# A change to a kernel

A Trainium2 kernel in Tile. Each change is traced through the code before it is run; then its result is given, and at the end why.

## The inputs

From the reference program:

~~~python
D_MODEL = 1024
BATCH = 1
SEQ = 1024
DEPTH = 1
N_ATT_HEADS = 8
HEAD_DIM = 64
ATT_WIDTH = N_ATT_HEADS * HEAD_DIM
Q_BLOCK = 128
CONV_WIDTH = 512
CONV_K = 3
N_GROUPS = 4
EXPERTS_PER_GROUP = 4
N_EXPERTS = N_GROUPS * EXPERTS_PER_GROUP
TOP_K_IN_GROUP = 2
D_EXPERT = 256
PLE_DIM = 256
EPS = 1e-6
NEG_INF = -1e30
PROJ_SIZES = (ATT_WIDTH, ATT_WIDTH, ATT_WIDTH, N_ATT_HEADS,
              CONV_WIDTH, CONV_WIDTH, CONV_WIDTH, D_MODEL, D_MODEL)
PROJ_WIDTH = 3 * ATT_WIDTH + N_ATT_HEADS + 3 * CONV_WIDTH + 2 * D_MODEL
kernel_name = "hybrid_fox_shortconv_hmoe_block"
_drawn_inputs = setup_inputs
def setup_inputs(seed: int = 0) -> dict:
    key = jax.random.key(seed)
    ks = jax.random.split(key, 24)
    L, D = DEPTH, D_MODEL
    f32 = jnp.float32
    def nrm(k, shape, scale):
        return jax.random.normal(k, shape, f32) * scale
    def gain(k, shape):
        return 1.0 + 0.05 * jax.random.normal(k, shape, f32)
    return {
        "x": nrm(ks[0], (BATCH, SEQ, D), 1.0),
        "p": nrm(ks[1], (DEPTH, BATCH, SEQ, PLE_DIM), 1.0),
        "attn_norm_g": gain(ks[2], (L, D)),
        "w_in": nrm(ks[3], (L, D, PROJ_WIDTH), D ** -0.5),
        "b_f": 1.0 + 3.0 * jax.random.uniform(ks[4], (L, N_ATT_HEADS), f32),
        "q_norm_g": gain(ks[5], (L, HEAD_DIM)),
        "k_norm_g": gain(ks[6], (L, HEAD_DIM)),
        "conv_w": nrm(ks[7], (L, CONV_K, CONV_WIDTH), CONV_K ** -0.5),
        "w_out_att": nrm(ks[8], (L, ATT_WIDTH, D), ATT_WIDTH ** -0.5),
        "w_out_conv": nrm(ks[9], (L, CONV_WIDTH, D), CONV_WIDTH ** -0.5),
        "w_o": nrm(ks[10], (L, D, D), D ** -0.5),
        "ffn_norm_g": gain(ks[11], (L, D)),
        "w_rg": nrm(ks[12], (L, D, N_GROUPS), D ** -0.5),
        "b_rg": nrm(ks[13], (L, N_GROUPS), 0.01),
        "w_re": nrm(ks[14], (L, D, N_EXPERTS), D ** -0.5),
        "b_re": nrm(ks[15], (L, N_EXPERTS), 0.01),
        "w_gate": nrm(ks[16], (L, N_EXPERTS, D, D_EXPERT), D ** -0.5),
        "w_up": nrm(ks[17], (L, N_EXPERTS, D, D_EXPERT), D ** -0.5),
        "w_down": nrm(ks[18], (L, N_EXPERTS, D_EXPERT, D), D_EXPERT ** -0.5),
        "ple_norm_g": gain(ks[19], (L, D)),
        "w_pg": nrm(ks[20], (L, D, D), D ** -0.5),
        "w_ple": nrm(ks[21], (L, PLE_DIM, D), PLE_DIM ** -0.5),
    }
def setup_inputs(seed=0):
    import zlib
    import numpy as np
    out = dict(_drawn_inputs(seed))
    spreads = {}
    factors = {'q_norm_g': 4.421, 'k_norm_g': 4.69, 'b_rg': 7.815, 'b_re': 7.338, 'ple_norm_g': 6.962}
    for name, (base, spread) in spreads.items():
        noise = np.random.default_rng([zlib.crc32(name.encode()), seed]).standard_normal(out[name].shape)
        drawn = base * np.exp(spread * noise) if base else spread * noise
        out[name] = __import__('jax').numpy.asarray(drawn.astype(out[name].dtype))
    for name, factor in factors.items():
        out[name] = (out[name] * factor).astype(out[name].dtype)
    return out
~~~

## The kernel

This version passes the check below. Parts that the changes do not touch are left out, as marked.

~~~python
import itertools
from contextlib import ExitStack
import concourse.bass as bass
import concourse.tile as tile
from concourse import mybir
from concourse.bass import ds
from concourse._compat import with_exitstack
F32 = mybir.dt.float32
F32R = mybir.dt.float32r
BF = mybir.dt.bfloat16
FP16 = mybir.dt.float16
I32 = mybir.dt.int32
AF = mybir.ActivationFunctionType
ALU = mybir.AluOpType
AX = mybir.AxisListType
PSUM = bass.MemoryType.PSUM
S = 1024
D = 1024
NT = 8
H = 8
DH = 64
PAIRS = 4
E = 16
C = 176
EPS = 1e-6
WARM = 64
WOJ = (1, 1, 1, 1, 1, 1, 1, 1)
WOEP = (1, 4, 7)
EA = 1
WRAW = 10
OVR = 2
NPL = 3
NPW = 4
FIRST = ('AhB0l1aC23hlDhblx',)
OVE = 8
NQ = 6
NG = 1
NR = 6
GR = ([0, 1], [2], [3])
B0 = C + 64
LAST = 'kAkBaokCDbpkopkkkk'
LEAD = 8
FO = 5
XEV = (0, 1, 0, 1)
XS = 16.0
QS = 4.0
KS = 16.0
GS = 4096.0
HS = 256.0
PS = XS * HS
GPOOL = [6, 7]
POB = 4
MASK = 60000.0
QNB = 2
@with_exitstack
def trunk_layer(ctx: ExitStack, tc: tile.TileContext, x, wq0, wq, wc, wgb, wga, wA, wB, wo, wr,
                we, wpg, wple, pT, vecs, gains, out):
    nc = tc.nc
    def f(ap):
        return ap.bitcast(F32)
    def pool(stack, name, bufs=1, **kw):
        return stack.enter_context(tc.tile_pool(name=name, bufs=bufs, reuse_waits="tile", **kw))
# ... lines 63 to 67 left out
    h2_d = tc.dram_tile([S, 2 * D], FP16, name="h2d")
    mark_d = tc.dram_tile([1, 1], F32, name="mark")
    pl_d = tc.dram_tile([S, D], F32, name="pld")
    JB = C // 128
# ... lines 72 to 75 left out
    vt = const.tile([128, 64], F32, name="vt")
    nc.sync.dma_start(vt, vecs)
    identF = const.tile([128, 128], F32, name="identF")
# ... lines 79 to 81 left out
    identB = const.tile([128, 128], BF, name="identB")
# ... lines 83 to 85 left out
    identH = const.tile([128, 128], FP16, name="identH")
    nc.gpsimd.memset(identH, 1.0)
    nc.gpsimd.affine_select(identH, identH, pattern=[[1, 128]], compare_op=ALU.is_equal, fill=0.0,
                            base=0, channel_multiplier=-1)
    mh = const.tile([128, 1], F32, name="mh")
    nc.vector.memset(mh, -0.5)
    def rsqrt(dst, src, n, parts, bias=EPS, eng=nc.vector):
        eng.tensor_scalar(dst, src, 1.0 / n, bias, op0=ALU.mult, op1=ALU.add)
        nc.gpsimd.tensor_tensor(dst, dst, mh.to_broadcast(parts), op=ALU.pow)
    def split(hi, lo, src, lo_eng=None, scale=None):
        if scale is not None:
            nc.scalar.activation(hi, src, AF.Copy, scale=scale)
            nc.vector.scalar_tensor_tensor(lo, src, scale, hi, op0=ALU.mult, op1=ALU.subtract)
            return
        nc.scalar.activation(hi, src, AF.Copy)
        (lo_eng or nc.vector).tensor_tensor(lo, src, f(hi), op=ALU.subtract)
    def mm3(acc, whi, wlo, xhi, xlo, k, nk):
        nc.tensor.matmul(acc, lhsT=whi, rhs=xhi, start=k == 0, stop=False)
        nc.tensor.matmul(acc, lhsT=whi, rhs=xlo, start=False, stop=False)
        nc.tensor.matmul(acc, lhsT=wlo, rhs=xhi, start=False, stop=k == nk - 1)
    def bank(tag, bufs):
        return ps.tile([128, 512], F32, name=tag, tag=tag, bufs=bufs)
    def acc_bank():
        return bank("acc", 2)
    def tr_bank():
        return bank("tr", 2)
    def s_bank():
        return bank("s", 3)
    def o_bank():
        return bank("o", 1)
    def row_norm(work, xt, gb, ht, xg=None, grow=1.0):
        junk = [s_bank(), s_bank()]
        ss = work.tile([128, 4], F32, name="rn_ss", bufs=2)
# ... lines 119 to 130 left out
    def transpose_split(src, hi, lo, scale=None):
        for g in range(2):
            tr = tr_bank()
            for c in range(4):
                nc.tensor.transpose(tr[:, c * 128:(c + 1) * 128],
                                    src[:, (4 * g + c) * 128:(4 * g + c + 1) * 128], identF)
            t3 = tr.rearrange("p (c t) -> p c t", c=4)
            split(hi[:, 4 * g:4 * g + 4], lo[:, 4 * g:4 * g + 4], t3, scale=scale)
    hstack = ExitStack()
    hp = pool(hstack, "hT")
    hTh = hp.tile([128, 8, S], FP16, name="hTh")
    hTl = hp.tile([128, 8, S], FP16, name="hTl")
    bmh = hp.tile([128, 4, S], FP16, name="bmh")
    bml = hp.tile([128, 4, S], FP16, name="bml")
    astack = ExitStack()
    ap_ = pool(astack, "att", side="right")
    gA = ap_.tile([128, D], F32, name="base", bufs=3)
    cs = ap_.tile([8, S], F32, name="cs")
    mask = ap_.tile([128, 128], FP16, name="mask")
# ... lines 150 to 152 left out
    identM = ap_.tile([128, 128], FP16, name="identM")
    nc.gpsimd.tensor_scalar(identM, identH, MASK, 0.0, op0=ALU.mult, op1=ALU.add)
    gqk = ap_.tile([128, 4, DH], F32, name="gqk")
    def tokens_load(t):
        xt = ap_.tile([128, D], F32, name="P", bufs=4)
        nc.sync.dma_start(xt, x[t * 128:(t + 1) * 128, :])
        return xt
    def tokens_in(t, xt=None):
        if xt is None:
            xt = tokens_load(t)
        if t in GPOOL:
            nc.gpsimd.tensor_tensor(xg := ap_.tile([128, D], F32, name="base", bufs=3), xt, gA, op=ALU.mult)
            row_norm(ap_, xt, None, xg, xg)
            xt = xg
        else:
            row_norm(ap_, xt, gA, xt)
        transpose_split(xt, hTh[:, :, t * 128:(t + 1) * 128], hTl[:, :, t * 128:(t + 1) * 128], XS)
    def wq_raw(p, k):
        if p == 0 and k > 2:
            raw = (ap_.tile([128, S], F32, name="hl", bufs=2) if k < 5 else
                   ap_.tile([128, 2 * S], F32, name="pTr", bufs=3))[:, :392]
        else:
            raw = ap_.tile([128, 392], F32, name="wraw", bufs=3)
        if p == 0:
            nc.sync.dma_start(raw, wq0[:, k, :])
        else:
            nc.gpsimd.dma_start(raw[:, :384], wq[p - 1, :, k, :])
        return raw
    def load_wq(p, raws=None):
        w = 392 if p == 0 else 384
        ws = []
        for k in range(8):
# ... lines 185 to 188 left out
            wh = ap_.tile([128, 392], FP16, name="wqh", bufs=9)
            wl = ap_.tile([128, 392], FP16, name="wql", bufs=9)
# ... lines 191 to 193 left out
    def project(p, t, w, ws, V, fz, KQ):
# ... lines 195 to 203 left out
        sq = ap_.tile([128, 256], F32, name="sq", bufs=2)
        nc.scalar.activation(sq, acc[:, :256], AF.Square)
        ss = ap_.tile([128, 8], F32, name="ss", bufs=2)
        nc.vector.tensor_reduce(ss[:, 0:4], sq.rearrange("p (h d) -> p h d", h=4), axis=AX.X, op=ALU.add)
        rsqrt(ss[:, 4:8], ss[:, 0:4], DH, [128, 4], EPS * PS * PS, nc.gpsimd)
        qn = ap_.tile([128, 4, DH], F32, name="qn", bufs=QNB)
# ... lines 210 to 217 left out
        rows = ap_.tile([128, 2, 3, 2, DH], FP16, name="rows", bufs=2)
# ... lines 219 to 224 left out
    def forget(hf, fz):
        tmp = ap_.tile([128, 5, 4, 8], F32, name="ft", bufs=1)
# ... lines 227 to 237 left out
        tr = tr_bank()
# ... lines 239 to 243 left out
        rows = [ap_.tile([128, S], F32, name="P", bufs=4) for _ in range(2)]
        c0s = ap_.tile([8, 4], F32, name="c0s", bufs=1)
# ... lines 246 to 250 left out
    def chunks(s, i):
        n = 256 * s + 128 * (i + 1)
        return [(c, min(512, n - c)) for c in range(0, n, 512)]
    def attend_s(p, s, hd, KQ):
        n = 256 * (s + 1)
        base = ap_.tile([128, S], F32, name="base", bufs=3)
        nc.gpsimd.dma_start(base[:, :n], brow[s][2 * p + hd:2 * p + hd + 1, :].to_broadcast([128, n]))
        pT_ = ap_.tile([128, 8, 2, 256], FP16, name="pTr", bufs=3)
        st = ap_.tile([128, 5, 2], F32, name="st", bufs=3)
        pts = []
        for i in range(2):
            qt = 2 * s + i
            nk = (qt + 1) * 128
            pt = ap_.tile([128, S], F32, name="P", bufs=4)
# ... lines 265 to 285 left out
        for i in range(2):
            qt = 2 * s + i
            r = st[:, 4, i:i + 1]
            hl = ap_.tile([128, 8, 2, 128], FP16, name="hl", bufs=2)
# ... lines 290 to 295 left out
    def attend_v(p, s, hd, P, V):
# ... lines 297 to 304 left out
        yl = ap_.tile([128, 256], F32, name="sq", bufs=2)
        y = ap_.tile([64, 256], F32, name="yo", bufs=2)
# ... lines 307 to 313 left out
    def block_in(m):
        p, t = blocks[m]
        if t == 0:
            W8[p] = load_wq(p, raw0 if p == 0 else None)
            st8["KQ", p] = ap_.tile([128, 6, S], FP16, name="KQ", bufs=2)
            st8["V", p] = ap_.tile([128, 2, 8, 128], FP16, name="V", bufs=2)
        if p == 0 and t % 4 == 0:
            st8["f", t // 4] = ap_.tile([128, 4, 8], F32, name="fz", bufs=2)
        yield from project(p, t, *W8[p], st8["V", p], st8.get(("f", t // 4)), st8["KQ", p])
    def block_out(m):
        p, t = blocks[m]
        if p == 0 and t % 4 == 3:
            with tc.high_priority(offset=30):
                forget(t // 4, st8["f", t // 4])
        yield 0
    def scores(n):
        p, s, hd = units[n]
        yield from attend_s(p, s, hd, st8["KQ", p])
    def values(n):
        p, s, hd = units[n]
        yield from attend_v(p, s, hd, st8.pop(("P", n)), st8["V", p])
# ... lines 335 to 339 left out
    def fill_load(i):
        if i < len(jobs):
            kind, j = jobs[i]
            FR[i] = ap_.tile([128, 1024], F32, name="fraw", bufs=2)
            nc.gpsimd.dma_start(FR[i], wc[j, "CUB".index(kind)] if kind in "CUB" else (wga if kind == "g" else wgb)[j])
    def fill_split(i):
        if i < len(jobs):
            raw = FR.pop(i)
            wh = ap_.tile([128, 1024], FP16, name="fwh", bufs=2)
            wl = ap_.tile([128, 1024], FP16, name="fwl", bufs=2)
            for h in range(2):
                hs = slice(h * 512, (h + 1) * 512)
                split(wh[:, hs], wl[:, hs], raw[:, hs], scale=HS)
            FW[i] = [t.rearrange("p (k m) -> p k m", k=8) for t in (wh, wl)]
    def fill_done(kind, j, h, a):
        hs = slice(h * 512, (h + 1) * 512)
        if kind == "C" or kind == "g":
            if h == 0:
                conv[kind] = ap_.tile([128, S], F32, name="fg", bufs=3)
# ... lines 359 to 361 left out
        elif kind == "U":
            if h == 0:
                conv["cu"] = ap_.tile([128, S + 2], F32, name="cu", bufs=1)
                nc.gpsimd.memset(conv["cu"][:, 0:2], 0.0)
            cu = conv["cu"]
            nc.vector.scalar_tensor_tensor(cu[:, 2 + h * 512:2 + (h + 1) * 512], a, 1.0 / PS, conv["C"][:, hs],
                                           op0=ALU.mult, op1=ALU.mult)
            if h == 1:
                tt = conv["t"] = ap_.tile([128, S], F32, name="fg", bufs=3)
# ... lines 371 to 381 left out
        halves = [(i, h) for i in range(len(jobs)) for h in range(2)]
# ... lines 383 to 399 left out
    def fill_halves(n):
        if n < 24:
            return 2 if n < 2 else 1
        return (1, 1, 2, 2)[units[n][1]]
# ... lines 404 to 420 left out
    def drain(*gens):
        for g in gens:
            for _ in g:
                pass
    def weave(main, points, fill, total):
        used = 0
        for i in range(points):
            next(main)
            while used < total * (i + 1) / points:
                c = next(fill, None)
                if c is None:
                    break
                used += c
        drain(main, fill)
    order = ExitStack()
    extra = filler()
    for m in range(LEAD):
# ... lines 438 to 443 left out
        if m + 2 + 0 < NT and m + 2 + 0 >= 2:
            if m == 0:
                for i in range(2, 2 + 0):
                    tokens_in(i)
            tokens_in(m + 2 + 0, xs.get(m + 2))
        if m in (5, 6):
            drain(itertools.islice(extra, 8))
        if not True:
            drain(block_in(m))
# ... lines 453 to 455 left out
    for n in range(len(units)):
# ... lines 457 to 462 left out
        if n + LEAD < len(blocks):
            proj = block_in(n + LEAD)
            fills.append(itertools.islice(proj, FO))
            total += 8 * 480
        if n + LEAD - 1 < len(blocks):
            fills.append(block_out(n + LEAD - 1))
        if n + LEAD < len(blocks):
            fills.append(proj)
        fills.append(itertools.islice(extra, 8 * fill_halves(n)))
        total += fill_halves(n) * 8 * 640
        weave(values(n), units[n][1] + 1, itertools.chain(*fills), total)
    order.close()
    drain(extra)
# ... lines 476 to 479 left out
    yh = yp.tile([128, 4, S], FP16, name="yh")
    yl_ = yp.tile([128, 4, S], FP16, name="yl")
# ... lines 482 to 484 left out
    cp = pool(cstack, "conv", side="right")
    pieces = itertools.count()
    def wpiece(src, kn, pl_=None):
        i = next(pieces)
        pl_, n = (cp, 2) if pl_ is None and i % 2 == 0 else (ep, 2)
        raw = pl_.tile([128, 1024], F32, name="wraw", bufs=2 if pl_ is cp else 1)
        nc.sync.dma_start(raw, src)
        wh = pl_.tile([128, 1024], FP16, name="wh", bufs=n)
        wl = pl_.tile([128, 1024], FP16, name="wl", bufs=n)
        split(wh, wl, raw, scale=HS)
        return (wh.rearrange("p (k m) -> p k m", k=kn), wl.rearrange("p (k m) -> p k m", k=kn))
    def gt_(n=5):
        return ep.tile([128, S], F32, name="g", bufs=n)
    def feat_mm(wp, h):
        acc = acc_bank()
        for k in range(8):
            mm3(acc, wp[0][:, k], wp[1][:, k], hTh[:, k, h * 512:(h + 1) * 512],
                hTl[:, k, h * 512:(h + 1) * 512], k, 8)
        return acc
# ... lines 504 to 521 left out
    for p in range(4):
        yr = cp.tile([128, 1024], F32, name="wraw", bufs=2)
# ... lines 524 to 529 left out
    mTh = mp.tile([128, 8, S], FP16, name="mTh")
    mTl = mp.tile([128, 8, S], FP16, name="mTl")
    wp_ = pool(mstack, "wo")
    wos = []
    def wo_in():
        k = len(wos)
        raw = wp_.tile([128, D], F32, name="woraw", bufs=1) if k not in WOEP else ep.tile([128, D], F32, name="wraw", bufs=1)
        nc.sync.dma_start(raw, wo[:, k, :])
        wh = wp_.tile([128, D], FP16, name="woh", bufs=8)
        wl = wp_.tile([128, D], FP16, name="wol", bufs=8)
        split(wh, wl, raw, scale=HS)
        wos.append((wh, wl))
    def merge_in(j):
        if j % 2 == 0:
            wAs.append(wpiece(wA[j // 2], 4, ep))
        ga, gb = gt_(), gt_()
        for t, d in ((ga, sga_d), (gb, cgb_d)):
            nc.sync.dma_start(t, d[j])
        nc.scalar.activation(ga, ga, AF.Sigmoid)
        return ga, gb
    def merge(j, ga, gb):
        wAp = wAs[j // 2]
        jj = slice((j % 2) * 128, (j % 2 + 1) * 128)
        for h in range(2):
            hs = slice(h * 512, (h + 1) * 512)
            a = acc_bank()
            for k in range(4):
                mm3(a, wAp[0][:, k, jj], wAp[1][:, k, jj], yh[:, k, hs], yl_[:, k, hs], k, 4)
            nc.vector.scalar_tensor_tensor(ga[:, hs], a, 1.0 / PS, ga[:, hs], op0=ALU.mult, op1=ALU.mult)
            nc.gpsimd.tensor_tensor(ga[:, hs], ga[:, hs], gb[:, hs], op=ALU.add)
            split(mTh[:, j, hs], mTl[:, j, hs], ga[:, hs], scale=XS)
# ... lines 561 to 574 left out
    x2 = xp.tile([128, NT, D], F32, name="x2")
    lg = xp.tile([128, NT, 20], F32, name="lg")
# ... lines 577 to 579 left out
    wpl = plep.tile([128, 2, D], F32, name="wpl")
# ... lines 581 to 584 left out
    pTs = [pl_.tile([128, 2, n * 128], F32, name=f"pT{n}") for n, pl_ in ((NPL, plp0), (NT - NPL, plep))]
    fstack = ExitStack()
    fp = pool(fstack, "fw", side="right")
    gF = fp.tile([128, D], F32, name="gF")
    nc.sync.dma_start(gF, gains[1:2, :].to_broadcast([128, D]))
    nc.vector.tensor_scalar(gF, gF, XS, None, op0=ALU.mult)
    wrt = fp.tile([128, 8, 20], F32, name="wrt")
    wrf = fp.tile([128, 4, 20], F32, name="wrf")
    wrb = fp.tile([128, 8, 60], BF, name="wrb")
    wrp = fp.tile([128, 8, 2, 20], FP16, name="wrp")
# ... lines 595 to 602 left out
    def out_proj(t, h, mid=None):
        tok = slice(t * 128, (t + 1) * 128)
        hs = slice(h * 512, (h + 1) * 512)
        a = acc_bank()
        for k in range(8):
            if k == 5 and mid:
                mid()
            wh, wl = wos[k]
            nc.tensor.matmul(a, lhsT=mTh[:, k, tok], rhs=wh[:, hs], start=k == 0, stop=False)
            nc.tensor.matmul(a, lhsT=mTl[:, k, tok], rhs=wh[:, hs], start=False, stop=False)
            nc.tensor.matmul(a, lhsT=mTh[:, k, tok], rhs=wl[:, hs], start=False, stop=k == 7)
        nc.vector.scalar_tensor_tensor(x2[:, t, hs], a, 1.0 / PS, x2[:, t, hs], op0=ALU.mult, op1=ALU.add)
    def norm2(t):
        h2 = fp.tile([128, D], F32, name="h2", bufs=1)
        rs = row_norm(fp, x2[:, t], gF, h2)
        hs = fp.tile([128, 2, D], FP16, name="h2s", bufs=2)
        nc.scalar.activation(hs[:, 0], h2, AF.Copy)
        nc.vector.tensor_tensor(hs[:, 1], h2, hs[:, 0], op=ALU.subtract)
        nc.scalar.dma_start(h2_d[t * 128:(t + 1) * 128, :], hs.rearrange("p a d -> p (a d)"))
        hT2 = fp.tile([128, 2, 8, 128], FP16, name="hT2", bufs=2)
        nc.sync.dma_start_transpose(hT2.rearrange("p a k t -> p (a k) t"), hs.rearrange("p a d -> p (a d)"))
        return hT2
    def router_rows(t, hT2):
        rb = o_bank()
        for k in range(8):
            nc.tensor.matmul(rb[:, :40], lhsT=hT2[:, 0, k], rhs=wrp[:, k].rearrange("p a e -> p (a e)"), start=k == 0,
                             stop=False)
            nc.tensor.matmul(rb[:, :20], lhsT=hT2[:, 1, k], rhs=wrp[:, k, 0], start=False, stop=k == 7)
        sm = fp.tile([128, 20], F32, name="sm", bufs=2)
        nc.vector.tensor_reduce(sm, rb[:, :40].rearrange("p (w e) -> p e w", e=20), axis=AX.X, op=ALU.add)
        nc.vector.scalar_tensor_tensor(lg[:, t], sm, 1.0 / PS, vt[:, 14:34], op0=ALU.mult, op1=ALU.add)
    def pieces(src, parts, rest, eng, extra):
        nc.scalar.activation(parts[0], src, AF.Copy)
        nc.vector.tensor_tensor(rest, src, parts[0], op=ALU.subtract)
        if extra:
            extra()
        nc.scalar.activation(parts[1], rest, AF.Copy)
        eng.tensor_tensor(parts[2], rest, parts[1], op=ALU.subtract)
    def x2_t(t, g, fast=False, extra=None):
        xT = [fp.tile([128, 512], BF, name=f"x2T{i}", bufs=1) for i in range(3)]
        rest = fp.tile([128, 512], F32, name="rest", bufs=1)
        tr = tr_bank()
        for c in range(4):
            nc.tensor.transpose(tr[:, c * 128:(c + 1) * 128], x2[:, t, (4 * g + c) * 128:(4 * g + c + 1) * 128], identF)
        pieces(tr, xT, rest, nc.vector if fast else nc.gpsimd, extra)
        return xT
    def router_mm(t, xT, rs):
        rb = o_bank()
        nb = sum(len(p) == 3 for p in xT)
        for k in range(8):
            kk = slice((k % 4) * 128, (k % 4 + 1) * 128)
            if len(xT[k // 4]) == 1:
                nc.tensor.matmul(rb[:, 60:80], lhsT=xT[1][0][:, kk], rhs=wrf[:, k - 4], start=k == 4, stop=k == 7)
                continue
            for i in range(3):
                nc.tensor.matmul(rb[:, :60], lhsT=xT[k // 4][i][:, kk], rhs=wrb[:, k], start=k == 0 and i == 0,
                                 stop=k == 4 * nb - 1 and i == 2)
        sm = fp.tile([128, 20], F32, name="sm", bufs=2)
        nc.vector.tensor_reduce(sm, rb[:, :100 - 20 * nb].rearrange("p (w e) -> p e w", e=20), axis=AX.X, op=ALU.add)
        nc.vector.scalar_tensor_tensor(lg[:, t], sm, rs, vt[:, 14:34], op0=ALU.mult, op1=ALU.add)
    def gt(name, shape, dt=F32):
        return gp.tile([128] + shape, dt, name=name)
    def bc(ap, shape):
        return ap.to_broadcast([128] + shape)
    V_ = nc.vector
# ... lines 668 to 689 left out
    NM = 16 * -(-C // 128)
# ... lines 691 to 693 left out
    CUTS = (0, 4, 6, NT)
# ... lines 695 to 700 left out
    def slot_table(tb, new, n, a, b, last):
        w = b - a
        for c in range(2):
            for t in range(w):
                A = new([128], FP16)
                B = new([n], FP16)
                V_.tensor_scalar(A, lane, jlo[:, c, a + t:a + t + 1], None, op0=ALU.is_equal)
                V_.tensor_scalar(B, lane[:, :n], slot[:, c, a + t:a + t + 1], tokid[:, a + t:a + t + 1],
                                 op0=ALU.is_equal, op1=ALU.mult)
                nc.tensor.matmul(tb[:, :n], lhsT=A, rhs=B, start=c == 0 and t == 0 and a == 0,
                                 stop=last and c == 1 and t == w - 1)
    def place(ts, hi):
        V_.scalar_tensor_tensor(jlo[:, :, ts], hi, -128.0, rank[:, :, ts], op0=ALU.mult, op1=ALU.add)
        V_.scalar_tensor_tensor(slot[:, :, ts], hi, float(E), eid[:, :, ts], op0=ALU.mult, op1=ALU.add)
    def route(a, b, tb):
        n = b - a
        ts = slice(a, b)
        def tmp(name, shape, dt=F32):
            return rt.tile([128] + shape, dt, name=f"{name}{n}")
        x = lg[:, ts].rearrange("p t (s e) -> p (t s) e", e=4)
        G = tmp("G", [5 * n, 4, 4], BF)
        Q = tmp("Q", [5 * n, 4, 4], BF)
        xj, xi = bc(x[:, :, None, :], [5 * n, 4, 4]), bc(x[:, :, :, None], [5 * n, 4, 4])
        V_.tensor_tensor(Q, xj, xi, op=ALU.is_equal)
        V_.tensor_tensor(G, xj, xi, op=ALU.is_gt)
        V_.tensor_tensor(Q, Q, bc(low[:, None], [5 * n, 4, 4]), op=ALU.mult)
        V_.tensor_tensor(G, G, Q, op=ALU.add)
        cr = tmp("cr", [5 * n * 4])
        V_.tensor_reduce(cr, G.rearrange("p s i j -> p (s i) j"), axis=AX.X, op=ALU.add)
        R = tmp("R", [2, n, 5, 4], BF)
        V_.tensor_tensor(R.rearrange("p c t s e -> p c (t s e)"), bc(cr[:, None], [2, 20 * n]),
                         bc(both[:, :, None], [2, 20 * n]), op=ALU.is_equal)
        OH = tmp("OH", [2, n, 4, 4], BF)
# ... lines 734 to 762 left out
        slot_table(tb, lambda sh, dt: rt.tile([128] + sh, dt, name=f"oh{sh[0]}", bufs=4), NM,
# ... lines 764 to 767 left out
        V_.tensor_reduce(gm, gl, axis=AX.X, op=ALU.max)
# ... lines 769 to 772 left out
        V_.tensor_reduce(gv, ge, axis=AX.X, op=ALU.add)
# ... lines 774 to 777 left out
        V_.tensor_reduce(v, w, axis=AX.X, op=ALU.add)
# ... lines 779 to 782 left out
        V_.tensor_scalar(den, ed, 1.0, None, op0=ALU.add)
# ... lines 784 to 793 left out
    for t in range(NT - 1):
# ... lines 795 to 803 left out
        if t in CUTS[1:3]:
            i = CUTS.index(t)
            for _ in route(CUTS[i - 1], t, tb):
                pass
    def ple_mm(t, h, get=acc_bank):
        a = get()
        pTt, i = (pTs[0], t) if t < NPL else (pTs[1], t - NPL)
        for k in range(2):
            nc.tensor.matmul(a, lhsT=pTt[:, k, i * 128:(i + 1) * 128],
                             rhs=wpl[:, k, h * 512:(h + 1) * 512], start=k == 0, stop=k == 1)
        return a
    def ple_out(t, po):
        nc.scalar.dma_start(pl_d[t * 128:(t + 1) * 128, :], po)
    T = NT - 1
    ET = mybir.EngineType
# ... lines 819 to 822 left out
    ss = fp.tile([128, 4], F32, name="rn_ss", bufs=2)
    nc.scalar.activation(sq[0], x2[:, T, :512], AF.Square, accum_out=ss[:, 0:1])
    last = [x2_t(T, 0, True)]
    h2 = fp.tile([128, D], F32, name="h2", bufs=1)
    nc.gpsimd.tensor_tensor(h2[:, :512], x2[:, T, :512], gF[:, :512], op=ALU.mult)
    out_proj(T, 1)
    tr = tr_bank()
    for c in range(4):
        nc.tensor.transpose(tr[:, c * 128:(c + 1) * 128], x2[:, T, (4 + c) * 128:(5 + c) * 128], identF)
    xf = wp_.tile([128, D], F32, name="woraw", bufs=1)[:, :512]
    nc.scalar.activation(xf[:, :256], tr[:, :256], AF.Copy)
    V_.tensor_copy(xf[:, 256:], tr[:, 256:])
    nc.scalar.activation(sq[1], x2[:, T, 512:], AF.Square, accum_out=ss[:, 1:2])
    last.append([xf])
# ... lines 837 to 842 left out
    h2T = plep.tile([128, 2, D], FP16, name="h2T")
    nc.scalar.activation(h2T[:, 0], h2, AF.Copy, scale=ss[:, 3:4])
    nc.sync.dma_start(h2_d[T * 128:, 0:D], h2T[:, 0])
    V_.scalar_tensor_tensor(h2T[:, 1], h2, ss[:, 3:4], h2T[:, 0], op0=ALU.mult, op1=ALU.subtract)
    nc.sync.dma_start(h2_d[T * 128:, D:], h2T[:, 1])
    fstack.close()
    mstack.close()
    ring = (pool(ctx, "wring"), WRAW, 14, 14)
    def ring_tile(name, i):
        return ring[0].tile([128, 1024], F32 if i == 1 else FP16, name=name, bufs=ring[i])
    def wring(src, gain=None):
        raw = ring_tile("wraw", 1)
        nc.sync.dma_start(raw, src)
        wh = ring_tile("wh", 2)
        wl = ring_tile("wl", 3)
        split(wh, wl, raw, scale=HS if gain is None else gain)
        return wh, wl
    po = [ring_tile("wraw", 1) for _ in range(NPW)]
    def evac(t, h, a):
        nc.scalar.activation(po[t][:, h * 512:(h + 1) * 512], a, AF.Copy)
        if h:
            ple_out(t, po[t])
    evac(0, 0, p00)
    third = route(CUTS[2], NT, tb)
    next(third)
    w0 = []
    def gate_hi(ws, src):
        i = len(ws)
        raw = ring_tile("wraw", 1)
        nc.sync.dma_start(raw, src(i))
        wh = ring_tile("wh", 2)
        wl = ring_tile("wl", 3)
        nc.scalar.activation(wh, raw, AF.Copy, scale=HS)
        ws.append((wh, wl, raw))
    def gate_lo(w):
        wh, wl, raw = w
        V_.scalar_tensor_tensor(wl, raw, HS, wh, op0=ALU.mult, op1=ALU.subtract)
    def w0_hi():
        gate_hi(w0, lambda i: we[0, :, i * 1024:(i + 1) * 1024])
    def w0_lo(i):
        gate_lo(w0[i])
    def ple_at(t, h, get):
        if t < NPL:
            evac(t, h, ple_mm(t, h, get))
    ple_at(0, 1, acc_bank)
    next(third)
    ple_at(1, 0, tr_bank)
    w0_hi()
    next(third)
    ple_at(1, 1, tr_bank)
    w0_hi()
    tk = V_.tensor_copy(toki, tb[:, :NM])
# ... lines 895 to 902 left out
    pstack.close()
    xstack = ExitStack()
    xq = pool(xstack, "moe", side="right")
    NB = (4, 2)
    gpg = plep.tile([128, 8], F32, name="gpg")
    V_.tensor_scalar(gpg, vt[:, 56:64], HS, None, op0=ALU.mult)
    tails = [xq.tile([128, 2 * D], FP16, name=f"xtail{i}") for i in range(2)]
    for tl in tails:
        nc.gpsimd.memset(tl.bitcast(F32), 0.0)
    turns = itertools.cycle(tails)
    def expert_in(n, idx):
        tiles = [(0, 128)] if n <= 128 else [(0, 128), (128, n - 128)]
        xg = []
        for b, (o, r) in enumerate(tiles):
            xt = next(turns) if b else xq.tile([128, 2 * D], FP16, name="xg", bufs=NB[0])
            nc.gpsimd.indirect_dma_start(out=xt[:r], out_offset=None, in_=h2_d,
                                         in_offset=bass.IndirectOffsetOnAxis(ap=idx[b][:r], axis=0))
            xg.append(xt)
        return tiles, xg
    def expert_t(n, tiles, xg, xT=None, groups=range(4)):
        if xT is None:
            xT = xq.tile([128, 8, 2, C], FP16, name="xT", bufs=NB[1])
        for g in groups:
            tr = tr_bank().bitcast(FP16)
            t4 = tr.rearrange("p (c h t) -> p c h t", c=2, h=2)
            for b, (o, r) in enumerate(tiles):
                for c in range(2):
                    for h in range(2):
                        at = h * D + (2 * g + c) * 128
                        nc.tensor.transpose(t4[:, c, h, o:o + 128], xg[b][:, at:at + 128], identH)
            x4 = xT[:, 2 * g:2 * g + 2, :, :n]
            if XEV[g]:
                V_.tensor_copy(x4, t4[:, :, :, :n])
            else:
                nc.scalar.activation(x4, t4[:, :, :, :n], AF.Copy)
        return xT
    def gate_up(src):
        ws = []
        for i in range(4):
            gate_hi(ws, src)
            gate_lo(ws[i])
        return ws
    def expert_half(n, xT, ws, ft, u):
        w = ws[2 * ft + u]
        wh, wl = [t.rearrange("p (k m) -> p k m", k=8) for t in w[:2]]
        a = acc_bank() if u == 0 else bank("s", 3)
        for k in range(8):
            nc.tensor.matmul(a[:, :n], lhsT=wh[:, k], rhs=xT[:, k, 0, :n], start=k == 0, stop=False)
            nc.tensor.matmul(a[:, :n], lhsT=wh[:, k], rhs=xT[:, k, 1, :n], start=False, stop=False)
        for k in range(8):
            nc.tensor.matmul(a[:, :n], lhsT=wl[:, k], rhs=xT[:, k, 0, :n], start=False, stop=k == 7)
        return a
    hids, done = [], []
    def expert_act(n, ga, up):
        sg = xq.tile([128, C], F32, name="sg", bufs=2)
        nc.scalar.activation(sg[:, :n], ga[:, :n], AF.Sigmoid, scale=1.0 / PS)
        V_.scalar_tensor_tensor(sg[:, :n], ga[:, :n], 1.0 / PS, sg[:, :n], op0=ALU.mult, op1=ALU.mult)
        V_.scalar_tensor_tensor(sg[:, :n], up[:, :n], XS / PS, sg[:, :n], op0=ALU.mult, op1=ALU.mult)
        hq = xq.tile([128, B0 + 128], FP16, name="hq", bufs=4)
        nc.scalar.activation(hq[:, :n], sg[:, :n], AF.Copy)
        hids.append(V_.tensor_tensor(hq[:, B0:], sg[:, :128], hq[:, :128], op=ALU.subtract))
        if n > 128:
            nc.gpsimd.memset(hq[:, n:192], 0.0)
            V_.tensor_tensor(hq[:, 192:B0], sg[:, 128:n], hq[:, 128:n], op=ALU.subtract)
        return hq
    def expert_hid(n, xT, ws, ft):
        return expert_act(n, *[expert_half(n, xT, ws, ft, u) for u in range(2)])
    def expert_out(b, o, r, hid, wd, ydst, via=None):
        yt = xq.tile([128, D], F32, name="xg", bufs=NB[0]) if via else xq.tile([128, D], F32, name="yt", bufs=NB[1])
        for h in range(2):
            hs = slice(h * 512, (h + 1) * 512)
            a = bank("s", 3)
            for k in range(2):
                hq = hid[k]
                wh, wl = wd[k]
                if b:
                    def both():
                        nc.tensor.matmul(a[:B0 - 128], lhsT=hq[:, 128:B0], rhs=wh[:, hs], start=k == 0, stop=k == 1)
                    if k == 0:
                        both()
                    nc.tensor.matmul(a[:r], lhsT=hq[:, 128:128 + r], rhs=wl[:, hs], start=False, stop=False)
                    if k:
                        both()
                    continue
                nc.tensor.matmul(a, lhsT=hq[:, :128], rhs=wh[:, hs], start=k == 0, stop=False)
                nc.tensor.matmul(a, lhsT=hq[:, B0:], rhs=wh[:, hs], start=False, stop=False)
                nc.tensor.matmul(a, lhsT=hq[:, :128], rhs=wl[:, hs], start=False, stop=k == 1)
            if b:
                nc.scalar.activation(yt[64:64 + r, hs], a[64:64 + r], AF.Copy, scale=1.0 / PS)
                done.append(V_.scalar_tensor_tensor(yt[:r, hs], a[:r], 1.0 / PS, yt[64:64 + r, hs], op0=ALU.mult, op1=ALU.add))
            elif h:
                nc.scalar.activation(yt[:, hs], a, AF.Copy, scale=1.0 / PS)
            else:
                V_.tensor_scalar(yt[:, hs], a, 1.0 / PS, None, op0=ALU.mult)
        (via or nc.scalar).dma_start(ydst(b, r), yt[:r])
    def down_w(src):
        return [wring(src(4)), wring(src(5))]
    def idx_of(e):
        return [toki[:, e:e + 1], toki[:, E + e:E + e + 1]]
    def we_src(e):
        return lambda i: we[e, :, i * 1024:(i + 1) * 1024]
    xin = {e: expert_in(C, idx_of(e)) for e in range(2)}
    ws = w0
    xTs = {0: expert_t(C, *xin[0], None, [0])}
    w0_lo(3)
    expert_t(C, *xin[0], xTs[0], [1])
    a3 = ple_mm(3, 1, s_bank)
    expert_t(C, *xin[0], xTs[0], [2, 3])
    evac(3, 1, a3)
    mark = nc.sync.dma_start(mark_d, xin[0][1][1][0:1, 0:2].bitcast(F32))
    with tc.issue_after(mark.ins):
        wd = down_w(we_src(0))
    window.close()
    with tc.issue_after(tk.ins):
        next(third)
        cnt = gt("cnt", [4])
        sl7 = gt("sl7", [2 * NT])
# ... lines 1020 to 1023 left out
        cnt1 = gp.tile([1, 4], F32, name="cnt1")
        V_.tensor_reduce(cnt1[:, 0:1], cT[:1, :128], axis=AX.X, op=ALU.max)
        over = gp.tile([1, 1], I32, name="over")
        V_.tensor_scalar(over, cnt1[:, 0:1], float(C), None, op0=ALU.is_ge)
    def put(e):
        return lambda b, r: Y_d[e * C + b * 128:e * C + b * 128 + r, :]
# ... lines 1030 to 1034 left out
    lows = iter([(e, i) for e in (1, 2) for i in range(4)])
    for e, seq in enumerate(FIRST):
        with tc.issue_after(mark.ins):
            halves, acts, nx = {}, [], None
            xT = xTs.pop(e)
            for c in seq:
                if c in "ABCD":
                    i = "ABCD".index(c)
                    halves[c] = expert_half(C, xT, allw[e], i // 2, i % 2)
                elif c in "0123":
                    nx = expert_t(C, *xin[e + 1], nx, [int(c)])
                elif c == "h":
                    we_, i = next(his)
                    gate_hi(allw[we_], we_src(we_))
                elif c == "l":
                    we_, i = next(lows)
                    gate_lo(allw[we_][i])
                elif c == "w":
                    wds[e] = wds.get(e, []) + [wring(we_src(e)(4 + len(wds.get(e, []))))]
                elif c == "x":
                    xin[e + 2] = expert_in(C, idx_of(e + 2))
                elif c in "op":
                    expert_out("op".index(c), *prev[0]["op".index(c)], *prev[1:])
                else:
                    acts.append(expert_act(C, *[halves[k] for k in ("AB", "CD")[len(acts)]]))
            xTs[e + 1] = nx
            prev = (xin.pop(e)[0], acts, wds[e], put(e))
    e0 = len(FIRST)
    order.close()
    order.enter_context(tc.manual_schedule(engines={ET.PE}))
    for e in range(e0, E - 1):
# ... lines 1066 to 1068 left out
        with ExitStack() as held:
            if e < 3:
                held.enter_context(tc.issue_after(mark.ins))
            if e < E:
# ... lines 1073 to 1080 left out
                            gate_lo(ws[i])
                wd = down_w(we_src(e))
                if e + 2 < E:
                    xin[e + 2] = expert_in(C, idx_of(e + 2))
                xT, nx = xTs.pop(e), None
                hid = [expert_hid(C, xT, ws, 0)]
                if e + 1 < E:
                    nx = expert_t(C, *xin[e + 1], None, GR[0])
            if prev:
                expert_out(0, *prev[0][0], *prev[1:])
            if e < E:
                g1 = expert_half(C, xT, ws, 1, 0)
                if nx:
                    expert_t(C, *xin[e + 1], nx, GR[1])
                u1 = expert_half(C, xT, ws, 1, 1)
                hid.append(expert_act(C, g1, u1))
                if nx:
                    xTs[e + 1] = expert_t(C, *xin[e + 1], nx, GR[2])
            if prev:
                expert_out(1, *prev[0][1], *prev[1:])
            if e < E:
                prev = (xin.pop(e)[0], hid, wd, put(e))
    wps = []
    ws = gate_up(we_src(E - 1))
    wd = down_w(we_src(E - 1))
    xT = xTs.pop(E - 1)
    order.close()
    order.enter_context(tc.manual_schedule(engines={ET.PE, ET.Activation, ET.DVE}))
    own, halves, acts = xin[E - 1][0], {}, []
    for c in LAST:
        if c in "ABCD":
            i = "ABCD".index(c)
            halves[c] = expert_half(C, xT, ws, i // 2, i % 2)
        elif c == "k":
            k = len(wps)
            wps.append(wring(wpg[:, k, :], gain=gpg[:, k:k + 1]))
        elif c in "op":
            expert_out("op".index(c), *prev[0]["op".index(c)], *prev[1:], via=nc.sync if prev[0] is own else nc.gpsimd)
            if c == "p":
                prev = (own, acts, wd, put(E - 1))
        else:
            acts.append(expert_act(C, *[halves[k] for k in ("AB", "CD")[len(acts)]]))
    pos = [ring_tile("wraw", 1) for _ in range(NPW, NT)]
    def ple_late(i, get):
        t, h = NPW + i // 2, i % 2
        a = ple_mm(t, h, get)
        nc.scalar.activation(pos[t - NPW][:, h * 512:(h + 1) * 512], a, AF.Copy)
    def mix(t, tile_):
        for c in range(2):
            yg = tile_()
            got = nc.gpsimd.indirect_dma_start(out=yg, out_offset=None, in_=Y_d,
                                               in_offset=bass.IndirectOffsetOnAxis(ap=loci[:, c, t:t + 1], axis=0))
            V_.scalar_tensor_tensor(x2[:, t], yg, gate_m[:, c, t:t + 1], x2[:, t], op0=ALU.mult, op1=ALU.add)
        return got
    for i in range(NQ):
        ple_late(i, acc_bank if i % 4 < 2 else tr_bank)
    for t in range(NG):
        mix(t, lambda: xq.tile([128, D], F32, name="xg", bufs=NB[0]))
    order.close()
    xstack.close()
    NB = (2, 1)
    xq = pool(xstack, "over", side="right")
    ring = (xq, 2, OVR, OVR)
    with tc.If(ov > 0):
        tball = xq.tile([128, 128], I32, name="tball")
        thr = xq.tile([128, 7], F32, name="thr")
        nc.gpsimd.iota(thr, pattern=[[128, 7]], base=128, channel_multiplier=0, allow_small_or_imprecise_dtypes=True)
        cmp = xq.tile([128, 2 * NT, 7], F32, name="cmp")
        V_.tensor_tensor(cmp, bc(rank.rearrange("p c t -> p (c t)")[:, :, None], [2 * NT, 7]),
                         bc(thr[:, None, :], [2 * NT, 7]), op=ALU.is_ge)
        jhi = xq.tile([128, 2, NT], F32, name="jhi")
# ... lines 1152 to 1154 left out
        slot_table(tb2, lambda sh, dt: xq.tile([128] + sh, dt, name="xg", bufs=NB[0]), 128, 0, NT, True)
        V_.tensor_copy(tball, tb2[:, :128])
        with tc.For_i(JB * E, 8 * E, E) as jb:
            with tc.For_i(0, E) as ev:
                ix = xq.tile([128, 1], I32, name="ix")
                V_.tensor_copy(ix, tball[:, ds(jb + ev, 1)])
                def src(i):
                    return we[ds(ev, 1), :, i * 1024:(i + 1) * 1024].rearrange("a p m -> (a p) m")
                tl, xg = expert_in(128, [ix])
                xT = expert_t(128, tl, xg)
                ws, hid = [], []
                for ft in range(2):
                    for _ in range(2):
                        gate_hi(ws, src)
                        gate_lo(ws[-1])
                    hid.append(expert_hid(128, xT, ws, ft))
                expert_out(0, 0, 128, hid, down_w(src), lambda b, r: Yo_d[ds((jb + ev - JB * E) * 128, 128), :])
        ro = xq.tile([128, 2, NT], F32, name="ro")
        go = xq.tile([128, 2, NT], F32, name="go")
        lo_ = xq.tile([128, 2, NT], I32, name="lo_")
        V_.scalar_tensor_tensor(go, rank, float(C), gate.rearrange("p t c -> p c t"), op0=ALU.is_ge, op1=ALU.mult)
        V_.tensor_scalar(ro, jhi, float(JB), float(-JB), op0=ALU.max, op1=ALU.add)
        V_.scalar_tensor_tensor(ro, ro, float(E), eid, op0=ALU.mult, op1=ALU.add)
        V_.scalar_tensor_tensor(ro, ro, 128.0, jlo, op0=ALU.mult, op1=ALU.add)
        V_.tensor_copy(lo_, ro)
        for t in range(NT):
            for c in range(2):
                yg = xq.tile([128, D], F32, name="xg", bufs=NB[0])
                nc.gpsimd.indirect_dma_start(out=yg, out_offset=None, in_=Yo_d,
                                             in_offset=bass.IndirectOffsetOnAxis(ap=lo_[:, c, t:t + 1], axis=0))
                V_.scalar_tensor_tensor(x2[:, t], yg, go[:, c, t:t + 1], x2[:, t], op0=ALU.mult, op1=ALU.add)
    xstack.close()
    ip = pool(ctx, "fin", side="right")
    def combine(t):
        if t >= NG:
            got = mix(t, lambda: ip.tile([128, D], F32, name="yg", bufs=4))
        if t >= NPW:
            return pos[t - NPW]
        plt = ip.tile([128, D], F32, name="plt", bufs=2)
        with ExitStack() as held:
            if t >= NG:
                held.enter_context(tc.issue_after(got.ins))
            nc.gpsimd.dma_start(plt, pl_d[t * 128:(t + 1) * 128, :])
        return plt
    def turn(t):
        xh = ip.tile([128, 8, 128], FP16, name="xh", bufs=2)
        xl = ip.tile([128, 8, 128], FP16, name="xl", bufs=2)
        transpose_split(x2[:, t], xh, xl, 1.0)
        return xh, xl, row_norm(ip, x2[:, t], None, None, grow=HS)
    def final(t, plt, xh, xl, rs, mid):
        tok = slice(t * 128, (t + 1) * 128)
        ot = ip.tile([128, D], F32, name="ot", bufs=3)
        edges = (0, 512, 1024) if t < NT - 1 else (0, 512, 768, 1024)
        for lo, hi in zip(edges, edges[1:]):
# ... lines 1209 to 1220 left out
            if lo == 0:
                nx = mid()
        if t < NT - 1:
            nc.scalar.dma_start(out[0, tok, :], ot)
        return nx
    order.enter_context(tc.manual_schedule(engines={ET.PE}))
    with tc.high_priority():
# ... lines 1228 to 1239 left out
def layouts(i):
# ... lines 1241 to 1243 left out
    def kmaj(w):
        return w.reshape(w.shape[0] // 128, 128, w.shape[1]).transpose(1, 0, 2)
    w_in = kmaj(a["w_in"][0])
    q, k, v, fl, B_, C_, u_, ga, gb = np.split(w_in, [512, 1024, 1536, 1544, 2056, 2568, 3080, 4104], axis=2)
    def pair(p):
        s = slice(p * 128, (p + 1) * 128)
        return [q[:, :, s], k[:, :, s], v[:, :, s]]
    def chunks(w, n):
        m = w.shape[2] // n
        return np.stack([w[:, :, j * m:(j + 1) * m].reshape(128, -1) for j in range(n)])
# ... lines 1254 to 1272 left out
    vecs[:, 0] = np.tile(a["q_norm_g"][0], 2)
    vecs[:, 1] = np.tile(a["k_norm_g"][0], 2)
# ... lines 1275 to 1286 left out
    o["gains"][2, :256] = np.concatenate([np.tile(a["q_norm_g"][0], 2), np.tile(a["k_norm_g"][0], 2)])
    return {n: ac(z) for n, z in o.items()}
_ORDER = ["x", "wq0", "wq", "wc", "wgb", "wga", "wA", "wB", "wo", "wr", "we", "wpg", "wple", "pT", "vecs", "gains"]
def kernel(**inputs):
# ... lines 1291 to 1297 left out
    for name in _ORDER:
        a = laid[name]
        arrays[f"in_{name}_dram"] = a
        args.append(nc.dram_tensor(f"in_{name}_dram", a.shape, _mybir.dt.from_np(a.dtype), kind="ExternalInput").ap())
    args.append(nc.dram_tensor("out_0_dram", (1, 1024, 1024), _mybir.dt.float32, kind="ExternalOutput").ap())
# ... lines 1303 to 1307 left out
~~~

## The check

Each version is built for the chip and then run in the instruction-level simulator with its race detector on. The run must end, and the outputs must be finite and agree with the reference within bounds. A version can fail by a data race, a semaphore race, a deadlock, NaN or inf, wrong values, a read of memory that it has not written, or a refusal by the build. The simulator fills memory that was never written with NaN and refuses most reads of bytes that still belong to an earlier tile. Tile gives a tile its slot at its first write; tiles of one tag take their slots in the order in which the code first writes them, while other ready work may be reordered; a deadlock over slots is found when the kernel is built.

## Change 1, to the kernel above

~~~diff
--- before.py
+++ after.py
@@ -903,38 +903,49 @@
     pstack.close()
     xstack = ExitStack()
     xq = pool(xstack, "moe", side="right")
-    NB = (4, 2)
+    NB = (4, 3)
     gpg = plep.tile([128, 8], F32, name="gpg")
     V_.tensor_scalar(gpg, vt[:, 56:64], HS, None, op0=ALU.mult)
     tails = [xq.tile([128, 2 * D], FP16, name=f"xtail{i}") for i in range(2)]
     for tl in tails:
         nc.gpsimd.memset(tl.bitcast(F32), 0.0)
-    turns = itertools.cycle(tails)
-    def expert_in(n, idx):
+    def expert_in(n, idx, e=0):
         tiles = [(0, 128)] if n <= 128 else [(0, 128), (128, n - 128)]
         xg = []
         for b, (o, r) in enumerate(tiles):
-            xt = next(turns) if b else xq.tile([128, 2 * D], FP16, name="xg", bufs=NB[0])
-            nc.gpsimd.indirect_dma_start(out=xt[:r], out_offset=None, in_=h2_d,
+            xt = tails[e // 2 % 2] if b else xq.tile([128, 2 * D], FP16, name="xg", bufs=NB[0])
+            at = 64 * (e % 2) if b else 0
+            nc.gpsimd.indirect_dma_start(out=xt[at:at + r], out_offset=None, in_=h2_d,
                                          in_offset=bass.IndirectOffsetOnAxis(ap=idx[b][:r], axis=0))
             xg.append(xt)
         return tiles, xg
+    def expert_xT():
+        return xq.tile([128, 8, 2, C], FP16, name="xT", bufs=NB[1])
+    def tails_t(e, xa, xb):
+        for g in range(2):
+            tr = tr_bank().bitcast(FP16)
+            t4 = tr.rearrange("p (c h t) -> p c h t", c=4, h=2)
+            for c in range(4):
+                for h in range(2):
+                    at = h * D + (4 * g + c) * 128
+                    nc.tensor.transpose(t4[:, c, h], tails[e // 2 % 2][:, at:at + 128], identH)
+            nc.scalar.activation(xa[:, 4 * g:4 * g + 4, :, 128:], t4[:, :, :, :C - 128], AF.Copy)
+            V_.tensor_copy(xb[:, 4 * g:4 * g + 4, :, 128:], t4[:, :, :, 64:C - 64])
     def expert_t(n, tiles, xg, xT=None, groups=range(4)):
         if xT is None:
-            xT = xq.tile([128, 8, 2, C], FP16, name="xT", bufs=NB[1])
+            xT = expert_xT()
         for g in groups:
             tr = tr_bank().bitcast(FP16)
-            t4 = tr.rearrange("p (c h t) -> p c h t", c=2, h=2)
-            for b, (o, r) in enumerate(tiles):
-                for c in range(2):
-                    for h in range(2):
-                        at = h * D + (2 * g + c) * 128
-                        nc.tensor.transpose(t4[:, c, h, o:o + 128], xg[b][:, at:at + 128], identH)
-            x4 = xT[:, 2 * g:2 * g + 2, :, :n]
+            t4 = tr.rearrange("p (c h t) -> p c h t", c=2, h=2)[:, :, :, :128]
+            for c in range(2):
+                for h in range(2):
+                    at = h * D + (2 * g + c) * 128
+                    nc.tensor.transpose(t4[:, c, h], xg[0][:, at:at + 128], identH)
+            x4 = xT[:, 2 * g:2 * g + 2, :, :128]
             if XEV[g]:
-                V_.tensor_copy(x4, t4[:, :, :, :n])
+                V_.tensor_copy(x4, t4)
             else:
-                nc.scalar.activation(x4, t4[:, :, :, :n], AF.Copy)
+                nc.scalar.activation(x4, t4, AF.Copy)
         return xT
     def gate_up(src):
         ws = []
@@ -968,7 +979,7 @@
     def expert_hid(n, xT, ws, ft):
         return expert_act(n, *[expert_half(n, xT, ws, ft, u) for u in range(2)])
     def expert_out(b, o, r, hid, wd, ydst, via=None):
-        yt = xq.tile([128, D], F32, name="xg", bufs=NB[0]) if via else xq.tile([128, D], F32, name="yt", bufs=NB[1])
+        yt = xq.tile([128, D], F32, name="xg", bufs=NB[0]) if via else xq.tile([128, D], F32, name="yt", bufs=2)
         for h in range(2):
             hs = slice(h * 512, (h + 1) * 512)
             a = bank("s", 3)
@@ -1001,13 +1012,15 @@
         return [toki[:, e:e + 1], toki[:, E + e:E + e + 1]]
     def we_src(e):
         return lambda i: we[e, :, i * 1024:(i + 1) * 1024]
-    xin = {e: expert_in(C, idx_of(e)) for e in range(2)}
+    xin = {e: expert_in(C, idx_of(e), e) for e in range(2)}
     ws = w0
     xTs = {0: expert_t(C, *xin[0], None, [0])}
     w0_lo(3)
     expert_t(C, *xin[0], xTs[0], [1])
     a3 = ple_mm(3, 1, s_bank)
     expert_t(C, *xin[0], xTs[0], [2, 3])
+    xTs[1] = expert_xT()
+    tails_t(0, xTs[0], xTs[1])
     evac(3, 1, a3)
     mark = nc.sync.dma_start(mark_d, xin[0][1][1][0:1, 0:2].bitcast(F32))
     with tc.issue_after(mark.ins):
@@ -1035,7 +1048,7 @@
     lows = iter([(e, i) for e in (1, 2) for i in range(4)])
     for e, seq in enumerate(FIRST):
         with tc.issue_after(mark.ins):
-            halves, acts, nx = {}, [], None
+            halves, acts, nx = {}, [], xTs[e + 1]
             xT = xTs.pop(e)
             for c in seq:
                 if c in "ABCD":
@@ -1052,7 +1065,7 @@
                 elif c == "w":
                     wds[e] = wds.get(e, []) + [wring(we_src(e)(4 + len(wds.get(e, []))))]
                 elif c == "x":
-                    xin[e + 2] = expert_in(C, idx_of(e + 2))
+                    xin[e + 2] = expert_in(C, idx_of(e + 2), e + 2)
                 elif c in "op":
                     expert_out("op".index(c), *prev[0]["op".index(c)], *prev[1:])
                 else:
@@ -1081,8 +1094,8 @@
                             gate_lo(ws[i])
                 wd = down_w(we_src(e))
                 if e + 2 < E:
-                    xin[e + 2] = expert_in(C, idx_of(e + 2))
-                xT, nx = xTs.pop(e), None
+                    xin[e + 2] = expert_in(C, idx_of(e + 2), e + 2)
+                xT, nx = xTs.pop(e), xTs.get(e + 1)
                 hid = [expert_hid(C, xT, ws, 0)]
                 if e + 1 < E:
                     nx = expert_t(C, *xin[e + 1], None, GR[0])
@@ -1096,6 +1109,9 @@
                 hid.append(expert_act(C, g1, u1))
                 if nx:
                     xTs[e + 1] = expert_t(C, *xin[e + 1], nx, GR[2])
+                    if e % 2:
+                        xTs[e + 2] = expert_xT()
+                        tails_t(e + 1, xTs[e + 1], xTs[e + 2])
             if prev:
                 expert_out(1, *prev[0][1], *prev[1:])
             if e < E:
~~~

### Trace

1. Hunks in order.
   - `NB = (4, 3)`: tag `xT` goes from 2 to 3 slots.
   - `turns` is removed; `expert_in` takes `e`, selects `tails[e // 2 % 2]` and starts its gather at partition 0 or 64.
   - `expert_xT()` allocates an `xT` tile.
   - `tails_t` transposes one tail tile into two `tr` banks and writes columns 128: of two `xT` tiles.
   - `expert_t` now transposes only `xg[0]` and evacuates columns 0:128.
   - `yt` is fixed at 2 slots.
   - The prologue allocates `xTs[1]` and calls `tails_t(0, ...)`.
   - The FIRST loop starts with `nx = xTs[e + 1]` and passes `e + 2` to `expert_in`.
   - The main loop passes `e + 2`, reads `xTs.get(e + 1)`, and for odd e allocates `xTs[e + 2]` and calls `tails_t`.

2. Shapes in `tails_t`. A bank is 512 F32, so 1024 FP16 after the bitcast, which is c=4, h=2, t=128. Each g takes 8 transposes of 128 columns, filling the bank exactly. Source offsets `h * D + (4 * g + c) * 128` run from 0 to 1920, and 1920 + 128 = 2048 is the tile width. `C - 128` = 48; `64:C - 64` is 64:112, also 48 wide. The destination `xa[:, 4g:4g+4, :, 128:]` is [128, 4, 2, 48]. Shapes match. ScalarE and VectorE may read PSUM in any dtype, and the writes go to SBUF. An FP16 transpose into aligned pairs is the form the old `expert_t` had, with an even width of 128. Each overwrites, so nothing accumulates across the eight.

3. Do both halves of a tail tile hold the right experts? e=0 writes `tails[0][0:48]`, e=1 writes `tails[0][64:112]`, e=2 writes `tails[1][0:48]`, e=3 `tails[1][64:112]`, e=4 `tails[0][0:48]`. Partitions 48:64 and 112:128 stay zero from `nc.gpsimd.memset(tl.bitcast(F32), 0.0)`. The index operand `idx[b][:r]` stays on partitions 0:48 and only supplies offsets. All transposed bytes are written.

4. Reuse of the tail tiles: can the gather for e=4 overwrite `tails[0]` before its use? `xin[4]` is issued at e=2, while `tails_t(0, ...)` read `tails[0]` in the prologue. Tile records that write-after-read on the same tile. Pair (2,3): `xin[3]` is issued in e=1 before `tails_t(2, ...)` at the end of e=1. For the last pair, `xin[15]` is issued at e=13, followed by `tails_t(14, ...)` in the same trip. The order of calls supports each pair. `mark` reads `tails[0]` row 0, written by the gather of e=0.

5. Prologue and FIRST trip, with C = 176. `xTs[0]`: groups 0..3 fill columns 0:128, then `tails_t(0, xTs[0], xTs[1])` fills 128:176 of both. In 'AhB0l1aC23hlDhblx', the digits 0, 1, 2, 3 call `expert_t(C, *xin[e + 1], nx, [int(c)])` with `nx = xTs[1]`, so columns 0:128 of that same tile are filled. `xTs[e + 1] = nx` keeps it. Expert 1 has all 176 columns. This part closes on `halves, acts, nx = {}, [], xTs[e + 1]`.

6. Main trip e=1. `xT, nx = xTs.pop(e), xTs.get(e + 1)` gives tile 1 and None, since key 2 does not exist. `nx = expert_t(C, *xin[e + 1], None, GR[0])` makes tile 2; GR[1] and GR[2] complete groups 0..3 (GR is [0,1], [2], [3]). e is odd, so `xTs[3] = expert_xT()`, called T3a here, and `tails_t(2, xTs[2], xTs[3])` fills columns 128: of tile 2 and of T3a. Expert 2 is complete.

7. Main trip e=2. `xTs.get(3)` returns T3a. Is it then used? The next assignment is the unchanged line `nx = expert_t(C, *xin[e + 1], None, GR[0])`, with None as its `xT` argument. Inside, `if xT is None: xT = expert_xT()` creates another tile, T3b, and `nx` now names T3b. T3a is only in the dictionary. GR[1] and GR[2] then write T3b through `x4 = xT[:, 2 * g:2 * g + 2, :, :128]`. `xTs[e + 1] = expert_t(...)` replaces T3a with T3b. e=2 is even, so the `if e % 2:` body does not run. No printed line writes T3b columns 128:176.

8. Main trip e=3. `xT = xTs.pop(3)` is T3b, and `expert_hid(C, xT, ws, 0)` reaches `rhs=xT[:, k, 0, :n]` and `rhs=xT[:, k, 1, :n]` with n=176. Columns 128:176 are read without a write to this tile. Could lines 1066-1068 or 1073-1080 supply them? They stand before the creation of T3b within a trip, and the left-out top of trip 3 would have to write the tile's tail. The changed diff adds no such write there, and before the change the tails came only through `expert_t`. The second part ends around `gate_lo(ws[i])`, weight preparation. Nothing printed fills the gap.

9. What lies in those bytes? Three slots of tag `xT`: tiles 0, 1, 2 take three of them; T3a takes tile 0's; T3b takes a released one, either tile 1's or T3a's. Either way bytes 128:176 still belong to an earlier tile, since only the new tile's 0:128 are its own. Even if the values there happened to be T3a's correct tail, the simulator refuses such a read. If slot choice gave fresh bytes they would be NaN, again never written.

10. Does a slot deadlock at build come first? T3a at e=1 needs tile 0 released; its readers ended with FIRST trip 0, ahead on the PE. T3b at e=2 needs tile 1 or T3a released; tile 1's readers ended at e=1 and T3a's only accessors are the `tails_t` copies. In trip 3, tile 4 needs a slot: tile 2 was read in e=2 and T3a is dead. T5a at the end of trip 3 follows the last `expert_half` of expert 3, so no wait points forward. `yt` stays at the same 2 slots.

11. Space. `xT` grows by 8·2·176·2 = 5632 bytes. The moe pool is xg 16384 + tails 8192 + xT 16896 + sg 1408 + hq 2944 + yt 8192 = 54016. The ring is 40960 + 28672 + 28672 = 98304, x2 is 32768: 185088 in all. The wpl, pT and h2T tiles add about 17 to 20 KiB. Against about 212992 bytes usable, a few KiB remain for const and `gp`, whose tiles are partly left out, so the total cannot be formed. The overflow pool has xT and xg down to 1 and 2 slots; its `yt` doubles to 8192, but it stays near 44 KB, under the moe pool.

12. Overflow path: `expert_in(128, [ix])` has one tile, so the default e=0 is harmless. `expert_t` fills 128 columns, and n=128 is all that is read.

13. Weighing. The read of T3b's columns 128:176 in trip 3 is certain on every schedule and recurs for every odd expert from 3 to 15. A space refusal would come earlier but rests on an unformed sum. The forecast is a refused read of bytes that the tile never wrote and that belong to an earlier tile.

Verdict before the run: it reads memory that it has not written, or goes out of bounds (chance of passing: 2 in 100).

### Result

The version read memory that it had not written, or went out of bounds.

~~~text
RuntimeError: Attempt to read data for sbuf tensor xT_7728 (id: 992) accessed memory that's potentially conflicting with
  - xT_7156 (line 923, id: 921)
~~~

## Trying a fix

Steps 7 to 9 found this fault. The message's xT_7728 is likely T3b, and xT_7156 the earlier holder of its slot; line 923 is the tile call in `expert_xT`. The repair must pass `nx`, so the tile that received its tail gets the other columns.

~~~diff
--- before.py
+++ after.py
@@ -1099,5 +1099,5 @@
                 hid = [expert_hid(C, xT, ws, 0)]
                 if e + 1 < E:
-                    nx = expert_t(C, *xin[e + 1], None, GR[0])
+                    nx = expert_t(C, *xin[e + 1], nx, GR[0])
             if prev:
                 expert_out(0, *prev[0][0], *prev[1:])
~~~

For even e, `nx` is the tile whose columns 128: `tails_t` filled a trip earlier; for odd e it is None, and a new tile gets its tail at the end. Experts 2 to 15 thus have all 176 columns. Three slots suffice: tiles 4 and 5 follow the last reads of 1 and 2. Space does not grow, and the build already passed. A hidden wrong value or a race on the shared tail tiles remains a small risk. Chance of passing: 90 in 100.

The patched version passed the check.

The run confirms that the trips complete with race-free accesses and values within bounds in the simulator; the patched version was not run on a chip. The patch cures the fault and gives up nothing: the early tail transposes and the third `xT` slot remain. It adds no order beyond the writes to the prepared tile. The code shows no second place that drops a prepared tile.

## Why change 1 failed

The rule that decides the case is the check's own: most reads are refused when their bytes still belong to an earlier tile, as this matmul's was, and a new tile owns only what has been written to it. A tail written to one `xT` tile therefore does not serve another of the same tag. Before the change, one `expert_t` handle received both row blocks of an expert, through `x4 = xT[:, 2 * g:2 * g + 2, :, :n]`, so no second tile could come between them.

The code does not wholly settle the chip (not run), because it depends on the slot that the new tile takes. In a slot last held by another expert's tile, those columns hold that expert's data, and an odd expert from 3 to 15 with more than 128 routed tokens would compute wrong rows; in the slot of the discarded tile, they would happen to hold the right tail.

The trace in hindsight. The forecast was right. Step 7 decided it; steps 8 and 9 hold as well. Recounted: 48 tail columns, 5632 bytes per `xT` slot, 54016 for the listed moe tiles, 98304 for the ring, 185088 with `x2`. Step 8 leaned on left-out lines at the top of the trip, and step 11 could not form a total. The result shows that the build accepted the space and the slots. The patched version, which keeps the third `xT` slot and `tails_t`, also closes the doubts about gathers at partition 64 and reuse of a tail tile, as far as the simulator checks them.

To carry over. When a change fills part of a tile early and hands it to a later call through a dictionary, follow the handle to every consumer in both parities of the loop, and check that no call still passes None and allocates a fresh tile whose remaining columns nobody writes.
